# A change to a kernel

A Trainium2 kernel in raw Bass. Each change is traced through the code before it is run; then its result is given, and at the end why.

## The inputs

From the reference program:

~~~python
D_MODEL = 1024
BATCH = 1
SEQ = 256
DEPTH = 2
MIX_WIDTH = 2 * D_MODEL
RET_WIDTH = MIX_WIDTH // 4
SSD_WIDTH = MIX_WIDTH // 2
FOX_WIDTH = MIX_WIDTH // 4
RET_HEAD_DIM = 128
RET_HEADS = RET_WIDTH // RET_HEAD_DIM
SSD_HEAD_DIM = 64
SSD_HEADS = SSD_WIDTH // SSD_HEAD_DIM
SSD_GROUPS = 2
SSD_STATE = 128
CONV_K = 4
CONV_DIM = SSD_WIDTH + 2 * SSD_GROUPS * SSD_STATE
FOX_HEAD_DIM = 64
FOX_HEADS = FOX_WIDTH // FOX_HEAD_DIM
CHUNK = 128
Q_BLOCK = 128
ROPE_BASE = 10000.0
EPS = 1e-6
IN_SIZES = (RET_WIDTH, RET_WIDTH, RET_WIDTH, RET_WIDTH,
            CONV_DIM, SSD_HEADS, SSD_WIDTH,
            FOX_WIDTH, FOX_WIDTH, FOX_WIDTH, FOX_WIDTH,
            FOX_HEADS)
N_IN = sum(IN_SIZES)
IN_OFFSETS = tuple(int(v) for v in np.cumsum(IN_SIZES)[:-1])
GRID_W = 64
CTX_LEN = 256
CONV_DIM_2 = 512
CONV_K_2 = 31
MLSTM_HEADS = 4
MLSTM_DIM = 1024
MLSTM_HEAD_DIM = MLSTM_DIM // MLSTM_HEADS
MLSTM_CHUNK = 64
M_INIT = -1e30
ATTN_HEADS = 8
ATTN_KV_HEADS = 2
def setup_inputs(seed=0):
    out = dict(first_inputs(seed))
    for name, value in second_inputs(seed + 1).items():
        if name != "x":
            out[name + "_2"] = value
    return out
def setup_inputs(seed=0):
    import zlib
    import numpy as np
    out = dict(_drawn_inputs(seed))
    spreads = {}
    factors = {'norm_g': 5.324,
     'conv_b': 6.723,
     'd_skip': 9.439,
     'ssd_norm_g': 8.0,
     'b_forget': 3.666,
     'norm1_w_2': 7.552,
     'norm2_w_2': 6.51,
     'branch_gate_b_2': 8.0,
     'conv_dw_b_2': 8.0,
     'conv_ln_w_2': 8.0,
     'conv_ln_b_2': 8.0,
     'mlstm_norm_w_2': 8.0,
     'q_norm_w_2': 8.0,
     'k_norm_w_2': 8.0,
     'ffn_conv_b_2': 7.051}
    for name, (base, spread) in spreads.items():
        noise = np.random.default_rng([zlib.crc32(name.encode()), seed]).standard_normal(out[name].shape)
        drawn = base * np.exp(spread * noise) if base else spread * noise
        out[name] = jnp.asarray(drawn.astype(out[name].dtype))
    for name, factor in factors.items():
        out[name] = (out[name] * factor).astype(out[name].dtype)
    return out
~~~

## The kernel

This version passes the check below. Parts that the changes do not touch are left out, as marked.

~~~python
from contextlib import ExitStack
import numpy as np
import concourse.bass as bass
from concourse import mybir
F32 = mybir.dt.float32
F32R = mybir.dt.float32r
I32 = mybir.dt.int32
ALU = mybir.AluOpType
ACT = mybir.ActivationFunctionType
AX_X = mybir.AxisListType.X
P = 128
D = 1024
KT = D // P
SEQ = 256
CTX = 256
DEPTH = 2
EPS = 1e-6
# ... lines 18 to 26 left out
CONV_K, CONV_T = 4, 12
# ... lines 28 to 34 left out
TT = CTX + SEQ
# ... lines 36 to 38 left out
D_FF = 2816
FT = D_FF // P
# ... lines 41 to 46 left out
for _name, _n in [("ident", P), ("ones", 1), ("freq", 1), ("eps", 1), ("eps_eps", 1), ("eps64", 1), ("pick", 32), ("sign", 1), ("cneg", 1), ("blk", 2), ("rota", P), ("rotb", P),
                  ("low", P), ("up", P), ("axc", SEQ), ("axs", SEQ)]:
# ... lines 49 to 54 left out
def shape_constants():
# ... lines 56 to 71 left out
    put("low", (p[:, None] <= p[None, :]))
# ... lines 73 to 92 left out
    low = (p[:, None] <= p[None, :])
    d[:, CONST1["mask"][0]:][:, :CAUSAL] = np.concatenate([low, np.ones((P, P)), low], 1)
# ... lines 95 to 113 left out
        at = 0
# ... lines 115 to 131 left out
        at, n = SMALL[name]
# ... lines 133 to 140 left out
ADA_FIRST, ADA_BATCH, ADA_SHIFT = 4, 4, 21
# ... lines 142 to 144 left out
def conditioning_pairs():
# ... lines 146 to 155 left out
    assert len(order) == ADA_FIRST + len(hosts)
# ... lines 157 to 188 left out
def main_slots(w):
    def rows(a, l, r0, nk, c0, n):
        return a[l, r0:r0 + nk * P, c0:c0 + n].rearrange("(k p) n -> p k n", p=P)
    def out_rows(l, s, half):
        if half == 0:
            return [(KT, 0, 256, rows(w["w_out"], l, 4 * P, KT, s * 256, 256))]
        return [(4, 0, 256, rows(w["w_out"], l, r0, 4, s * 256, 256), k0) for k0, r0 in ((0, 0), (4, 12 * P))]
# ... lines 196 to 206 left out
        for part, off, n in (("fv", FV, 2), ("rq", RQ, 2), ("rk", RK, 2), ("xbc", XBC, 6), ("fq", FQ, 2), ("fk", FK, 2)):
            for s in range(n):
                yield whole((part, l, s), w["w_in"], l, off + s * 256)
        for part, s in SSD_GATES:
# ... lines 211 to 214 left out
    for l in range(DEPTH):
# ... lines 216 to 220 left out
        for part, off, n in (("mk", MK, 4), ("aq", AQ, 2), ("mq", MQ, 4), ("mv", MV, 4)):
# ... lines 222 to 229 left out
        for b, (name, nk) in enumerate((("w_conv_out_2", 4), ("w_attn_out_2", 4), ("w_mlstm_out_2", 8))):
# ... lines 231 to 242 left out
        for s in range(4):
            for part, nk in enumerate((8, 8, 6)):
                yield whole(("down", l, s, part), w["ffn_w_down_2"], l, s * 256, part * D, nk)
SPLIT_BUFS = 4
GATES_WHOLE = 3
def split_part(name):
# ... lines 249 to 252 left out
    if name[0] in ("mv", "mo") or name[0] == "bg" and 4 * name[2] + name[3] < GATES_WHOLE:
        return "back", name[1]
    if name[:2] == ("wo", 1):
        return "wo1", name[2]
    if name[:2] == ("wo", 2):
        return "wo2", name[2]
    if name[0] == "bg" and 4 * name[2] + name[3] >= GATES_WHOLE:
# ... lines 260 to 271 stand in the diff
def ring_places(names):
    kept = {name: l for l in range(DEPTH) for name in kept_slots(l)}
    order, last = list(range(RING)), [None] * RING
    places, prior, ahead_of_kept = [], [], {}
    for name in names:
        if name in kept and kept[name] not in ahead_of_kept:
            ahead_of_kept[kept[name]] = [last[r] for r in range(RING_OPEN, RING)]
            for r in range(RING_OPEN, RING):
                last[r] = ("kept", kept[name])
        r = next(r for r in order if name not in kept or r < RING_OPEN)
        places.append(r)
        prior.append(last[r])
        last[r] = name
# ... lines 285 to 293 left out
    def step(self, *names):
        self.n += 1
        for name in names:
            self.found[name] = (self.key, self.n)
        return self.sems[self.key], 1
    def wait_ge(self, sem, value):
        if self.seen.get(id(sem), 0) < value:
            self.eng.wait_ge(sem, value)
            self.seen[id(sem)] = value
def program(nc, w, out, known):
# ... lines 304 to 306 left out
    with ctx:
# ... lines 308 to 311 left out
        def under(shape, at=0):
            with ExitStack() as inner:
                if at:
                    inner.enter_context(nc.sbuf_tensor(f"ahead_{len(laid)}_{at}", [P, at], F32))
                return inner.enter_context(nc.sbuf_tensor(f"parts_{len(laid)}_{at}", shape, F32R))
        laid = [0]
        one_high, one_low = under([P, KT, SEQ], KT * SEQ), under([P, KT, SEQ])
        laid.append(1)
        h_low = under([P, KT, TT])
        hT = sb("hT", [P, KT, TT])
        laid.append(1)
        ring_low, h_keep = under([P, RING, KT * 256]), under([P, KT, TT], RING_OPEN * KT * 256)
        ring = sb("ring", [P, RING, KT * 256])
        w_high = sb("w_high", [P, SPLIT_BUFS, KT, P], F32R)
# ... lines 326 to 337 left out
            at, n = SMALL[name]
            return smalls[0:parts, at:at + n]
        dskip = small("dskip", P).rearrange("p (l t) -> p l t", l=DEPTH)
        rbias, nega = small("rbias", ROWS), small("nega", ROWS)
        mgb = small("mgb", ROWS).rearrange("p (l g) -> p l g", l=DEPTH)
        N_ARENA = 26910
        MIXED_AT, ROW_PARTS_AT = 15152, 23088
        V1_AT, RETP_AT = 4864, 25344
        CACC_AT, MQ_AT, MK_AT, AQ_AT, MO_AT, EM_AT = 2288, 4336, 8432, 16640, 18688, 24832
        MV_AT, PB_AT, FREE_AT = 12528, 20736, 19488
        laid.append(1)
        mixed_low = under([P, 16, SEQ], MIXED_AT)
        row_parts = under([P, CAUSAL], ROW_PARTS_AT)[0:ROWS, :]
        ssd_highs = under([P, 4, SEQ], V1_AT), under([P, 4, SEQ], RETP_AT)
        att_high, att_low = under([P, 4, TT], EM_AT), under([P, 4, TT], AQ_AT)
        mh_high, mh_low = (under([P, 4, TT]), under([P, 4, TT], MO_AT)), under([P, KT, TT], MQ_AT)
        h_high = {"one": one_high, "mix": under([P, KT, TT], MV_AT), "gate": under([P, KT, TT], PB_AT), "up": under([P, KT, TT], FREE_AT),
                  "down": under([P, FT, TT], FT * TT)}
        laid.append(1)
        merged_high, merged_low = (under([P, 4, TT], CACC_AT), under([P, 4, TT], AQ_AT)), under([P, KT, TT], MK_AT)
        a_parts = under([P, 2, TT])[0:ROWS, :, :]
# ... lines 359 to 364 stand in the diff
                self.at = at
            def __call__(self, *shape, parts=P):
                n = int(np.prod(shape))
                a = arena[0:parts, self.at:self.at + n]
                self.at += n
                assert self.at <= N_ARENA, self.at
                if len(shape) > 1:
# ... lines 372 to 394 left out
        assert A.at == V1_AT
# ... lines 396 to 404 left out
        assert A.at == MIXED_AT
# ... lines 406 to 410 left out
        assert A.at == ROW_PARTS_AT
# ... lines 412 to 415 left out
        assert A.at == RETP_AT
        ret_p = A(2, CAUSAL)
        A.at = RETP_AT + 4 * SEQ
# ... lines 419 to 423 left out
        assert X.at <= after_xpad
# ... lines 425 to 438 left out
        assert B.at == CACC_AT
        cacc = B(DW_T, TT)
        assert B.at == MQ_AT
        mq = B(KT, TT)
        assert B.at == MK_AT
# ... lines 444 to 446 left out
        assert mv_at == MV_AT
        assert B.at == AQ_AT
# ... lines 449 to 455 left out
        assert pb_at == PB_AT
        assert (ak_at, B.at) == (MO_AT, EM_AT)
# ... lines 458 to 465 left out
        assert M.at <= glup_at + 2 * 2 * (SEQ + DW_K - 1)
# ... lines 467 to 481 left out
        mo_low = Carve(ak_at)(4, TT)
        def m_tok(hd, t):
            return mq[:, 2 * hd + t // 2, t % 2 * M_DH:(t % 2 + 1) * M_DH]
        def mo_gate(t):
            return mo_low[:, t, :] if t < 4 else mk[:, t - 4, :]
        Ff = Carve()
        act = Ff(FT, TT)
# ... lines 489 to 495 stand in the diff
        for k in ("consts", "consts_2", "c_rows", "rows", "small", "x_in", "ctx_in", "stored"):
            sems[k] = ctx.enter_context(nc.semaphore(k))
        block = ctx.enter_context(nc.Block())
        slots = list(weight_slots(w))
        slot_of = {name: n for n, (name, _) in enumerate(slots)}
        place_of, prior_of, ahead_of_kept = ring_places([name for name, _ in slots])
        h_high["back"] = h_keep
        split_halves = [(name, j) for name, _ in slots if split_part(name) for j in range(1 if name[0] == "mg" else 2)]
        half_no = {half: n for n, half in enumerate(split_halves)}
        last_half = {split_part(name): n for n, (name, _) in enumerate(split_halves)}
        def half_size(n):
            name = split_halves[n][0]
            if name[0] == "mv":
                return KT // 2, 2 * P
            if name[0] == "bo" and name[2] < 2:
                return 4, P
            return FT - 2 * KT if name[0] == "down" and name[3] == 2 else KT, 16 if name[0] == "mg" else P
        def half_raw(n):
            (name, j), (nk, columns) = split_halves[n], half_size(n)
            if columns == 2 * P:
                return slot_view(name)[:, j * nk:(j + 1) * nk, :]
            return slot_view(name)[:, 0:nk, j * P:j * P + columns]
        def half_high(n):
            nk, columns = half_size(n)
            if columns == 2 * P:
                return w_high[:, n % SPLIT_BUFS, :, :].rearrange("p a b -> p (a b)").rearrange("p (k n) -> p k n", n=columns)
            return w_high[:, n % SPLIT_BUFS, 0:nk, 0:columns]
        def half_low(n):
            (name, j), (nk, columns) = split_halves[n], half_size(n)
            place = ring_low[:, place_of[slot_of[name]], :].rearrange("p (k n) -> p k n", k=KT)
            if columns == 2 * P:
                return place[:, j * nk:(j + 1) * nk, :]
            return place[:, 0:nk, j * P:j * P + columns]
# ... lines 529 to 531 left out
        def when(name):
            if known is None:
                return sems["pe"], 0
            key, value = known[name]
            return sems[key], value
        @block.sync
        def _(sync):
# ... lines 539 to 545 left out
            def load_slot(n):
                name, parts = slots[n]
                if prior_of[n] is not None and prior_of[n][0] == "kept":
                    kept_l = prior_of[n][1]
                    sp.wait_ge(*when(("h_high", "gate", kept_l, KT - 1)))
                    sp.wait_ge(*when(("used", ("bg", kept_l, 0, GATES_WHOLE - 1))))
                elif prior_of[n] is not None:
                    sp.wait_ge(*when(("used", prior_of[n])))
                for nk, c0, nn, src, *place in parts:
                    k0, p0, p1 = (place + [0, 0, P][len(place):])[0:3]
                    load(f"ring{place_of[n]}", slot_view(name)[p0:p1, k0:k0 + nk, c0:c0 + nn], src, ("slot", name))
# ... lines 557 to 582 left out
        def _(tensor):
# ... lines 584 to 601 left out
            def mm(o, a, b, first=True, last=True):
                return tensor.matmul(o, a, b, start=first, stop=last)
            def strip(o, wt, j, rhs, nk=KT, first=True, last=True, k0=0):
                for k in range(nk):
                    i = mm(o, wt[:, k, j * P:(j + 1) * P], rhs(k0 + k), first and k == 0, last and k == nk - 1)
                return i
            def split_strip(o, name, j, lo, low=h_low, k0=0, first=True, last=True, end=TT, high=None, parts=None):
                n = half_no[name, j]
                nk = half_size(n)[0]
                phase = split_part(name)
                parts = parts or phase
                def high_tile(k):
                    return h_high[phase[0]][:, k0 + k, lo:end] if high is None else high[k][:, lo:end]
                pe.wait_ge(*when(("w_high", n)))
                for k in range(nk):
                    pe.wait_ge(*when(("h_high",) + parts + (k0 + k,)))
                    mm(o, half_high(n)[:, k, :], high_tile(k), first and k == 0, False)
                pe.wait_ge(*when(("w_low", n)))
                for k in range(nk):
                    mm(o, half_low(n)[:, k, :], high_tile(k), False, False)
                for k in range(nk):
                    pe.wait_ge(*when(("h_low",) + parts + (k0 + k,)))
                    i = mm(o, half_high(n)[:, k, :], low[:, k0 + k, lo:end], False, last and k == nk - 1)
                return i
            def ada(n, halves=(0, 1)):
                batch, first = n // ADA_BATCH, n % ADA_BATCH * 2
                if first + halves[0] == 0:
                    unit(("ada_y", batch), ADA_BANK)
                u = ps[:, units[("ada_y", batch)], 0:256]
                last = 2 * ADA_BATCH - 1
                for m, slot in [(first + half, pair_slots(ada_pairs[n])[half]) for half in halves]:
                    pe.wait_ge(*when(("slot", slot)))
                    wt = slot_view(slot)
                    at = ADA_SHIFT - 3 * m
                    for turn in range(2):
                        for g in range(4):
                            k = 4 * turn + g
                            i = mm(u[g * 32:(g + 1) * 32, :], csel[:, k, at:at + 32], wt[:, k, :], m == 0 and turn == 0, m == last and turn == 1)
                    i.then_inc(*pe.step(("used", slot), *([("full", ("ada_y", batch))] if m == last else [])))
# ... lines 641 to 666 left out
            def first_layer(l):
# ... lines 668 to 684 left out
                def project_half(part, s, j, banks=None):
# ... lines 686 to 690 left out
                    i = split_strip(u, name, j, 0, one_low, end=SEQ)
                    i.then_inc(*pe.step(("used_half", half_no[name, j]), *([("used", name), ("full", name)] if j else [])))
# ... lines 693 to 700 left out
                def project_tok(part, n):
                    for s in range(n):
                        wt = take((part, l, s))
                        u = unit((part, l, s))
                        for b in range(2):
                            for k in range(KT):
                                pe.wait_ge(*when(("h1", l, k)))
                                i = mm(u[:, b * 256:(b + 1) * 256], h1[:, k, b * P:(b + 1) * P], wt[:, k, :], k == 0, k == KT - 1)
                            if b:
                                i.then_inc(*pe.step(("used", (part, l, s)), ("full", (part, l, s))))
# ... lines 711 to 713 left out
                wt = take(("dtf", l))
                u = unit(("dtf", l))
                for k in range(KT):
                    for g in range(0, ROWS, 32):
                        i = mm(u[g:g + 32, 0:SEQ], wt[:, k, 0:32], h1[:, k, :], k == 0, k == KT - 1)
                i.then_inc(*pe.step(("used", ("dtf", l)), ("full", ("dtf", l))))
# ... lines 720 to 802 left out
                def fox_scores(h):
# ... lines 804 to 806 left out
                    part = slice((h % 2) * 64, (h % 2 + 1) * 64)
# ... lines 808 to 818 left out
                    tensor.transpose(u[:, SEQ:CAUSAL], s[:, SEQ:CAUSAL], ident).then_inc(*pe.step(("full", ("foxt", l, h))))
# ... lines 820 to 845 left out
                def project_out(s, half, j):
# ... lines 847 to 851 left out
                    i = split_strip(u, name, j, 0, mixed_low, half * KT, end=SEQ, high=[mixed_high(half * KT + k) for k in range(KT)])
                    i.then_inc(*pe.step(("used_half", half_no[name, j]), *([("full", ("wo1", l, s, half)), ("used", name)] if j else [])))
# ... lines 854 to 886 left out
            def second_layer(l):
# ... lines 888 to 915 left out
                wt = take(("akv", l, 0))
# ... lines 917 to 923 left out
                for k in range(KT):
                    for b in range(4):
                        i = mm(u[:, b * P:(b + 1) * P], hT[:, k, b * P:(b + 1) * P], wt[:, k, P:2 * P], k + b == 0, k == KT - 1 and b == 3)
                    i.then_inc(*pe.step(("av_used", l, k), *([("full", ("av", l)), ("used", ("akv", l, 0))] if k == KT - 1 else [])))
                def project_slot(part, s, lo, branch=()):
                    name = (part, l) + branch + (s,)
                    take(name)
                    for j in range(2):
                        strip_name = (part, l) + branch + (2 * s + j,)
                        u = unit(strip_name)
                        i = split_strip(u[:, lo:TT], name, j, lo)
                        i.then_inc(*pe.step(("full", strip_name), ("used", name), ("used_half", half_no[name, j])))
# ... lines 936 to 940 left out
                def project_values(n, banks=tuple(range(8))):
# ... lines 942 to 949 left out
                    for k in range(KT):
                        pe.wait_ge(*when(("h_high", "back", l, k)))
                        pe.wait_ge(*when(("w_high", halves[k])))
                        mm(o, h_keep[:, k, at:at + P], half_high(halves[k])[:, k % 4, :], k == 0, False)
                    for k in range(KT):
                        pe.wait_ge(*when(("h_low", "back", l, k)))
                        mm(o, h_low[:, k, at:at + P], half_high(halves[k])[:, k % 4, :], False, False)
                    for k in range(KT):
                        pe.wait_ge(*when(("w_low", halves[k])))
                        i = mm(o, h_keep[:, k, at:at + P], half_low(halves[k])[:, k % 4, :], False, k == KT - 1)
                    i.then_inc(*pe.step(("full", ("mv", l, s, b2)), ("used", name), ("used_half", halves[0]), ("used_half", halves[KT - 1])))
# ... lines 961 to 965 left out
                i = split_strip(u[0:16, :], ("mg", l), 0, 0)
                i.then_inc(*pe.step(("full", ("mgraw", l)), ("used", ("mg", l)), ("used_half", half_no[("mg", l), 0])))
# ... lines 968 to 1022 left out
                def att_scores(n):
# ... lines 1024 to 1030 left out
                    for b in range(2):
                        for e in range(2):
                            part = slice(e * 64, (e + 1) * 64)
# ... lines 1034 to 1055 left out
                def project_mo(t):
# ... lines 1057 to 1060 left out
                    i = split_strip(u[:, lo:TT], name, t % 2, lo)
                    i.then_inc(*pe.step(("full", ("mo", l, t)), ("used", name), ("used_half", half_no[name, t % 2])))
                att_scores(0)
                for n in range(len(jobs)):
                    todo = quarters(n, len(jobs))
                    first = 1 if n else len(todo)
                    for quarter in todo[:first]:
                        project_values(quarter, VALUE_BANKS)
                    att_turn(n)
                    for quarter in todo[first:2]:
# ... lines 1071 to 1076 left out
                    for quarter in todo[max(first, 2):]:
# ... lines 1078 to 1150 left out
                for b, (high, low, parts) in enumerate(((ln_tiles, ln_low, ("ln", l)), (att_tiles, att_low, ("att", l)), (mh_tiles, mh_low, ("mh", l)))):
                    for s in range(4):
# ... lines 1153 to 1158 left out
                        for j in range(2):
                            u = unit(("bo", l, b, 2 * s + j))
                            i = split_strip(u[:, lo:TT], name, j, lo, low, high=high, parts=parts)
                            i.then_inc(*pe.step(("used_half", half_no[name, j]), ("full", ("bo", l, b, 2 * s + j)), ("used", name)))
                for s in range(4):
                    name = ("wo", 2, l, s, 0)
                    take(name)
                    for j in range(2):
                        u = unit(("wo2", l, 2 * s + j))
                        i = split_strip(u[:, lo:TT], name, j, lo, merged_low, high=[merged_high[k // 4][:, k % 4, :] for k in range(KT)])
                        i.then_inc(*pe.step(("used_half", half_no[name, j]), ("full", ("wo2", l, 2 * s + j)), ("used", name)))
                rotation[0] = tuple(range(8 if l else 7))
                norm(1, lo)
                for s in range(11):
                    for part in ("upa", "upg"):
                        if (part, s) != ("upa", 0):
                            project_slot(part, s, lo)
                            continue
                        wt = take((part, l, s))
                        norm_spread(1, lo)
                        for j in range(2):
                            u = unit((part, l, j))
                            for k in range(KT):
                                pe.wait_ge(*when(("h2", l, 1, k)))
                                i = mm(u[:, lo:TT], wt[:, k, j * P:(j + 1) * P], hT[:, k, lo:TT], k == 0, k == KT - 1)
                            i.then_inc(*pe.step(("full", (part, l, j)), ("used", (part, l, s))))
                for s in range(4):
                    us = [unit(("down", l, 2 * s + j)) for j in range(2)]
# ... lines 1187 to 1206 stand in the diff
            return ps[:, units[name], :]
        def full(name):
            return ("full", name)
        def read(name):
            return ("read", name)
        @block.scalar
        def _(scalar):
# ... lines 1214 to 1245 left out
            def high_parts(phase, n):
                while split_next[0] <= min(n, last_half[phase]):
# ... lines 1248 to 1250 left out
                    if m >= SPLIT_BUFS:
                        a.wait_ge(*when(("used_half", m - SPLIT_BUFS)))
                    scalar.activation(half_high(m), half_raw(m), ACT.Copy).then_inc(*a.step(("w_high", m)))
# ... lines 1254 to 1256 left out
            def first_layer(l):
# ... lines 1258 to 1357 left out
                def u_done(t):
# ... lines 1359 to 1361 left out
                    scalar.activation(mixed_high(t), mixed[:, t, :], ACT.Copy, scale=col(g1, "ssd_norm_g")[:, t:t + 1]).then_inc(*a.step(("h_high", "wo1", l, t)))
# ... lines 1363 to 1384 left out
                def mixed_highs(*tiles):
                    for t in tiles:
                        a.wait_ge(*when(("mixed", l, t)))
                        scalar.activation(mixed_high(t), mixed[:, t, :], ACT.Copy).then_inc(*a.step(("h_high", "wo1", l, t)))
# ... lines 1389 to 1429 left out
            def second_layer(l):
# ... lines 1431 to 1433 left out
                def norm(i2, lo, streams):
                    if l or i2:
                        load_root()
                    for t in range(KT):
                        if i2:
                            a.wait_ge(*when(("x2", l, 0, t)))
                            a.wait_ge(*when(("used", ("bg", l, 2, 3))))
                        elif l:
                            a.wait_ge(*when(("x2", l - 1, 1, t)))
                            a.wait_ge(*when(("used", ("upg", l - 1, 10))))
# ... lines 1444 to 1468 left out
                if l:
                    a.wait_ge(*when(full(("down", l - 1, KT - 1))))
# ... lines 1471 to 1506 left out
                for t in range(KT):
# ... lines 1508 to 1515 left out
                    if t >= 4:
                        for name in ahead_of_kept[l]:
                            a.wait_ge(*when(("used", name)))
                        for k in range(2 * t - 8, 2 * t - 6):
                            a.wait_ge(*when(("h_high", "mix", l, k)))
                            scalar.activation(h_keep[:, k, :], h_high["mix"][:, k, :].bitcast(F32), ACT.Copy).then_inc(*a.step(("h_high", "back", l, k)))
# ... lines 1522 to 1551 left out
                for n in range(len(jobs)):
# ... lines 1553 to 1555 left out
                    first = 1 if n else len(todo)
                    for quarter in todo[:first]:
                        values(quarter)
                    turned(n)
                    for quarter in todo[first:]:
# ... lines 1561 to 1620 left out
                def gates(s):
                    for j in range(2):
                        t = 2 * s + j
                        a.wait_ge(*when(("ucg", l, t)))
                        o = upc[:, s % 2, 1, j, lo:TT]
                        scalar.activation(o, o, ACT.Silu, bias=col(f"p2d_{l}", "ffn_conv_b_2")[:, FT + t:FT + t + 1]).then_inc(*a.step(("ugs", l, t)))
# ... lines 1627 to 1645 left out
                high_parts(("down", l), last_half["down", l])
# ... lines 1647 to 1649 left out
        def _(gpsimd):
            p = Steps(gpsimd, "pool", sems, found)
            gpsimd.memset(csel[:, :, :], 0.0).then_inc(*p.step("csel_zero"))
            def back_lows(l):
                first = half_no[("mv", l, 0), 0]
                for n in range(first, last_half["back", l] + 1):
                    if l and split_halves[n][0][0] == "mo" and split_halves[n][1]:
                        continue
                    p.wait_ge(*when(("w_high", n)))
                    nk = half_size(n)[0] // 2
                    for part in (slice(0, nk), slice(nk, 2 * nk)):
                        gpsimd.tensor_tensor(half_low(n)[:, part, :], half_raw(n)[:, part, :], half_high(n)[:, part, :].bitcast(F32), ALU.subtract).then_inc(*p.step(("w_low", n)))
                    if n == first + 1:
# ... lines 1663 to 1670 stand in the diff
            def angles():
                v.wait_ge(*when("small"))
                v.wait_ge(*when("cst"))
                v.wait_ge(*when("cst2"))
                vector.tensor_copy(posf, posi).then_inc(*v.step("posf"))
                v.wait_ge(*when("posf"))
                vector.tensor_scalar(ang, posf, const("freq"), None, ALU.mult, ALU.bypass).then_inc(*v.step("ang"))
                for o, off in ((sinT, 0.0), (cosT, HALF_PI)):
# ... lines 1679 to 1691 left out
                    vector.tensor_scalar(o, rem, -PI_INSIDE, None, ALU.max, ALU.bypass).then_inc(*v.step(("angle", off), "angles"))
# ... lines 1693 to 1701 left out
            def first_layer(l):
# ... lines 1703 to 1719 left out
                def weights_low(part, s, halves=(0, 1)):
                    for j in halves:
                        n = half_no[(part, l, s), j]
                        v.wait_ge(*when(("w_high", n)))
                        vector.tensor_tensor(half_low(n), half_raw(n), half_high(n).bitcast(F32), ALU.subtract).then_inc(*v.step(("w_low", n)))
                for t in range(KT):
                    v.wait_ge(*when(("h1", l, t)))
                    vector.tensor_copy(one_high[:, t, :], h1[:, t, :]).then_inc(*v.step(("h_high", "one", l, t)))
                if l == 0:
# ... lines 1729 to 1732 left out
                    vector.tensor_scalar(row_pick[:, F_ROW:32], pick[:, F_ROW:32], -1.0, None, ALU.mult, ALU.bypass).then_inc(*v.step("row_pick"))
# ... lines 1734 to 1744 left out
                vector.tensor_scalar(dt_a, dt_v, nega[:, l:l + 1], None, ALU.mult, ALU.bypass).then_inc(*v.step(("dt_a", l)))
# ... lines 1746 to 1752 left out
                vector.tensor_tensor(row_rest, dt_row[0:64], row_parts[0:64].bitcast(F32), ALU.subtract).then_inc(*v.step(("row_rest", l)))
# ... lines 1754 to 1756 left out
                vector.tensor_tensor(row_parts[0:32], row_rest[0:32], row_parts[0:32].bitcast(F32), ALU.subtract).then_inc(*v.step(("row_parts", l)))
                weights_low("rq", 0, (0,))
                v.wait_ge(*when(full(("fv", l, 1))))
                for t in range(KT):
                    v.wait_ge(*when(("h_high", "one", l, t)))
                    vector.tensor_tensor(one_low[:, t, :], h1[:, t, :], one_high[:, t, :].bitcast(F32), ALU.subtract).then_inc(*v.step(("h_low", "one", l, t)))
# ... lines 1763 to 1796 left out
                def conv(t):
# ... lines 1798 to 1800 left out
                    for k in range(CONV_K):
                        wk = col(g1, "conv_w")[:, k * CONV_T + t:k * CONV_T + t + 1]
                        x = xpad[:, t, k:k + SEQ]
                        last = (("conv", l, t),) if k == CONV_K - 1 else ()
                        if k == 0:
                            vector.tensor_scalar(xconv[:, t, :], x, wk, None, ALU.mult, ALU.bypass).then_inc(*v.step(("cv", l, t, k)))
                        else:
                            v.wait_ge(*when(("cv", l, t, k - 1)))
                            vector.scalar_tensor_tensor(out=xconv[:, t, :], in0=x, scalar=wk, in1=xconv[:, t, :], op0=ALU.mult, op1=ALU.add).then_inc(*v.step(("cv", l, t, k), *last))
# ... lines 1810 to 1843 left out
                def ssd_exponent(h):
# ... lines 1845 to 1850 left out
                    vector.tensor_scalar(ssd_e[:, h % 4, 0:SEQ], u[:, 0:SEQ], acol[:, 0, h:h + 1], 0.0, ALU.subtract, ALU.min).then_inc(*v.step())
                    vector.tensor_scalar(ssd_e[:, h % 4, SEQ:CAUSAL], u[:, SEQ:CAUSAL], acol[:, 1, h:h + 1], 0.0, ALU.subtract, ALU.min).then_inc(*v.step(("ssdd", l, h), read(("ssdb", l, h))))
# ... lines 1853 to 1865 left out
                def ssd_low(t):
                    v.wait_ge(*when(("h_high", "wo1", l, t)))
                    vector.scalar_tensor_tensor(out=mixed_low[:, t, :], in0=mixed[:, t, :], scalar=col(g1, "ssd_norm_g")[:, t:t + 1], in1=mixed_high(t).bitcast(F32), op0=ALU.mult, op1=ALU.subtract).then_inc(*v.step(("h_low", "wo1", l, t)))
# ... lines 1869 to 1881 left out
                def fox_prob(h):
# ... lines 1883 to 1887 left out
                    vector.tensor_scalar(s[:, 0:P], s[:, 0:P], fox_sum[:, hb, 0:1], None, ALU.mult, ALU.bypass).then_inc(*v.step())
                    vector.tensor_scalar(s[:, P:CAUSAL], s[:, P:CAUSAL], fox_sum[:, hb, 1:2], None, ALU.mult, ALU.bypass).then_inc(*v.step(("foxp", l, h)))
# ... lines 1890 to 1909 left out
                def mixed_lows(*tiles):
                    for t in tiles:
                        v.wait_ge(*when(("h_high", "wo1", l, t)))
                        vector.tensor_tensor(mixed_low[:, t, :], mixed[:, t, :], mixed_high(t).bitcast(F32), ALU.subtract).then_inc(*v.step(("h_low", "wo1", l, t)))
# ... lines 1914 to 1921 left out
                def weights_low_out(n):
                    n += half_no[("wo", 1, l, 0, 0), 0]
                    v.wait_ge(*when(("w_high", n)))
                    vector.tensor_tensor(half_low(n), half_raw(n), half_high(n).bitcast(F32), ALU.subtract).then_inc(*v.step(("w_low", n)))
                def add_out(s, half):
# ... lines 1927 to 1931 left out
                    for j in range(2):
                        t = 2 * s + j
                        u, x, gate = bank(("wo1", l, s, half))[:, j * SEQ:(j + 1) * SEQ], xT[:, t, :], mod1[:, l, 16 + t:17 + t]
                        last = [read(("wo1", l, s, half))] if j else []
                        if half:
                            v.wait_ge(*when(("x1", l, t, 0)))
                            vector.scalar_tensor_tensor(out=x, in0=u, scalar=gate, in1=x, op0=ALU.mult, op1=ALU.add).then_inc(*v.step(("x1", l, t), *last))
                        else:
                            vector.scalar_tensor_tensor(out=xconv[:, t, :], in0=u, scalar=gate, in1=rms1, op0=ALU.mult, op1=ALU.mult).then_inc(*v.step(("wo1_ssd", l, t), *last))
# ... lines 1941 to 1987 left out
            def second_layer(l):
# ... lines 1989 to 2029 left out
                def split_high(phase, ready, lo):
                    for t in range(KT):
                        v.wait_ge(*when(ready + (t,)))
                        vector.tensor_copy(h_high[phase][:, t, lo:TT], hT[:, t, lo:TT]).then_inc(*v.step(("h_high", phase, l, t)))
                def split_low(phase, last_use, lo):
                    for t in range(KT):
                        v.wait_ge(*when(("av_used", l, t) if phase == "mix" else full(last_use)))
                        v.wait_ge(*when(("h_high", phase, l, t)))
                        vector.tensor_tensor(h_low[:, t, lo:TT], hT[:, t, lo:TT], h_high[phase][:, t, lo:TT].bitcast(F32), ALU.subtract).then_inc(*v.step(*[("h_low", name, l, t) for name in ([phase, "back", "gate"] if phase == "mix" else [phase])]))
                def low_part(n):
                    if n <= last_half[split_part(split_halves[n][0])]:
                        v.wait_ge(*when(("w_high", n)))
                        vector.tensor_tensor(half_low(n), half_raw(n), half_high(n).bitcast(F32), ALU.subtract).then_inc(*v.step(("w_low", n)))
                norm(0, 0)
                if l:
                    v.wait_ge(*when(full(("down", l - 1, KT - 1))))
                mix_half = half_no[("cug", l, 0), 0]
                side = DW_K // 2
                first = 1 if lo else 0
                def glu(t):
                    v.wait_ge(*when(("sigg", l, t)))
                    v.wait_ge(*when(full(("cua", l, t))))
                    vector.tensor_tensor(glup[:, t, first:2, side:side + SEQ], bank(("cua", l, t))[:, lo:TT].rearrange("p (a b) -> p a b", b=SEQ), (em, dn)[t % 2][:, lo:TT].rearrange("p (a b) -> p a b", b=SEQ), ALU.mult).then_inc(*v.step(("glu", l, t), read(("cua", l, t))))
# ... lines 2053 to 2066 left out
                def gate_sums():
                    for d in range(2):
                        v.wait_ge(*when(("g_log", l, d)))
                        vector.scalar_tensor_tensor(out=g_e[:, d, :], in0=g_x[:, 2 * d + 1, :], scalar=0.0, in1=g_e[:, d, :], op0=ALU.min, op1=ALU.subtract).then_inc(*v.step(("g_lf", l, d)))
# ... lines 2071 to 2081 left out
                        vector.tensor_tensor(g_c[:, d, :], g_x[:, 2 * d, :], g_x[:, 2 * d + 1, :], ALU.subtract).then_inc(*v.step(("g_a", l, d)))
# ... lines 2083 to 2086 left out
                def gate_rows():
# ... lines 2088 to 2092 left out
                    vector.tensor_tensor(g_e[0:64], g_e[0:64], a_parts[0:64].bitcast(F32), ALU.subtract).then_inc(*v.step(("a_rest", l)))
# ... lines 2094 to 2096 left out
                    vector.tensor_tensor(a_parts[0:32], g_e[0:32], a_parts[0:32].bitcast(F32), ALU.subtract).then_inc(*v.step(("a_row", l, 0), ("a_row", l, 1)))
# ... lines 2098 to 2172 left out
                def att_prob(n):
                    h, c0, nk = jobs[n]
                    for b in range(2):
# ... lines 2176 to 2179 left out
                        vector.tensor_scalar(att_p[:, n % 2, b, 0:nk], att_p[:, n % 2, b, 0:nk], a_sum[:, at:at + 1], None, ALU.mult, ALU.bypass).then_inc(*v.step(("attp", l, n, b)))
# ... lines 2181 to 2196 left out
                def m_exponents(hd, d):
                    for s in range(4):
# ... lines 2199 to 2204 left out
                        vector.tensor_scalar(pbuf[:, d, s, a0:a1], bank(("ma", l, hd, d))[:, a0:a1], c, c, ALU.max, ALU.subtract).then_inc(*v.step(("md", l, hd, d, s), *names))
# ... lines 2206 to 2212 left out
                def m_masks(hd, d):
                    for s in range(4):
                        x = pbuf[:, d, s, s * P:(s + 1) * P]
                        v.wait_ge(*when(("mw", l, hd, d, s)))
                        if s * P >= lo:
                            vector.tensor_tensor(x, x, const("low" if d == 0 else "up"), ALU.mult).then_inc(*v.step(("mp", l, hd, d, s)))
                        else:
                            found[("mp", l, hd, d, s)] = found[("mw", l, hd, d, s)]
                def m_outs(hd, d):
                    tiles = range(lo // P, 4)
                    v.wait_ge(*when(("em", l)))
                    for t in tiles:
# ... lines 2225 to 2227 left out
                    for t in tiles:
# ... lines 2229 to 2234 left out
                    for t in tiles:
                        u, o, c = bank(("mn", l, hd, d, t))[:, 0:M_DH], m_tok(hd, t), m_r[:, d, t:t + 1]
                        names = [("mn", l, hd, d), ("mh", l, hd, d, t), read(("mn", l, hd, d, t))]
                        if d == 0:
                            vector.tensor_scalar(o, u, c, None, ALU.mult, ALU.bypass).then_inc(*v.step(*names))
# ... lines 2240 to 2261 left out
                vector.tensor_scalar(dn[:, lo:TT], bank(("lnm", l))[:, lo:TT], 1.0 / (4 * P), None, ALU.mult, ALU.bypass).then_inc(*v.step(("lnmean", l), read(("lnm", l))))
                v.wait_ge(*when(("lnmean", l)))
                for t in range(DW_T):
                    vector.tensor_tensor(cacc[:, t, lo:TT], cacc[:, t, lo:TT], dn[:, lo:TT], ALU.subtract).then_inc(*v.step(("lnc", l, t)))
# ... lines 2266 to 2278 left out
                def branch_parts(part, x, t0, high, low):
                    v.wait_ge(*when(("lnn", l, DW_T - 1)))
                    for k in range(4):
# ... lines 2282 to 2284 left out
                        vector.tensor_copy(high[:, k, lo:TT], x[:, t, lo:TT]).then_inc(*v.step(("h_high", part, l, t)))
                        v.wait_ge(*when(("h_high", part, l, t)))
                        vector.tensor_tensor(low[:, t, lo:TT], x[:, t, lo:TT], high[:, k, lo:TT].bitcast(F32), ALU.subtract).then_inc(*v.step(("h_low", part, l, t)))
                for t in range(DW_T):
                    v.wait_ge(*when(("ln", l, t)))
                    vector.tensor_copy(ln_high[:, t, lo:TT], cacc[:, t, lo:TT]).then_inc(*v.step(("h_high", "ln", l, t)))
                    v.wait_ge(*when(("h_high", "ln", l, t)))
                    vector.tensor_tensor(ln_low[:, t, lo:TT], cacc[:, t, lo:TT], ln_high[:, t, lo:TT].bitcast(F32), ALU.subtract).then_inc(*v.step(("h_low", "ln", l, t)))
                for j in range(2):
                    low_part(half_no[("bo", l, 0, 0), j])
                for t in range(KT):
                    v.wait_ge(*when(("h_high", "back", l, t)))
                    vector.tensor_copy(h_high["gate"][:, t, lo:TT], h_keep[:, t, lo:TT].bitcast(F32)).then_inc(*v.step(("h_high", "gate", l, t)))
                for b in range(3):
                    for t in range(KT):
# ... lines 2300 to 2322 left out
                        if b == 2:
                            high = merged_high[t // 4][:, t % 4, lo:TT]
                            v.wait_ge(*when(("merged", l, t)))
                            vector.tensor_copy(high, o).then_inc(*v.step(("h_high", "wo2", l, t)))
                            v.wait_ge(*when(("h_high", "wo2", l, t)))
                            vector.tensor_tensor(merged_low[:, t, lo:TT], o, high.bitcast(F32), ALU.subtract).then_inc(*v.step(("h_low", "wo2", l, t)))
# ... lines 2329 to 2346 left out
                for s in range(11):
                    for part, name in enumerate(("a", "g")):
                        for j in range(2):
                            t = 2 * s + j
                            at = part * FT + t
                            o = upc[:, s % 2, part, j, lo:TT].rearrange("p (a b) -> p a b", b=SEQ)
                            x = upad[:, s % 2, part, j, first:2, :]
# ... lines 2354 to 2363 left out
                                vector.tensor_scalar(o, x[:, :, 0:SEQ], w0, bias, ALU.mult, ALU.add).then_inc(*v.step(("uc0", l, part, t)))
                            else:
                                vector.tensor_scalar(o, x[:, :, 0:SEQ], w0, None, ALU.mult, ALU.bypass).then_inc(*v.step(("uc0", l, part, t)))
                            v.wait_ge(*when(("uc0", l, part, t)))
                            vector.scalar_tensor_tensor(out=o, in0=x[:, :, 1:SEQ + 1], scalar=w1, in1=o, op0=ALU.mult, op1=ALU.add).then_inc(*v.step(("uc1", l, part, t)))
                            v.wait_ge(*when(("uc1", l, part, t)))
                            vector.scalar_tensor_tensor(out=o, in0=x[:, :, 2:SEQ + 2], scalar=w2, in1=o, op0=ALU.mult, op1=ALU.add).then_inc(*v.step(("uc" + name, l, t)))
# ... lines 2371 to 2389 stand in the diff
                            low_part(first_half + m)
                    v.wait_ge(*when(full(("down", l, t))))
# ... lines 2392 to 2397 stand in the diff
                v.wait_ge(*when(("ugs", l, t)))
                vector.tensor_tensor(act[:, t, lo:TT], upc[:, s % 2, 0, j, lo:TT], upc[:, s % 2, 1, j, lo:TT], ALU.mult).then_inc(*v.step(("act", l, t)))
            for l in range(DEPTH):
                second_layer(l)
    return found
def quarters(n, jobs):
    at = lambda n: min(16, n * 16 // jobs + 1) if n else 0
    return list(range(at(n), at(n + 1)))
def m_sources(d, t):
    if d == 0:
        return list(range(t + 1))
    if t < 2:
# ... lines 2410 to 2441 left out
~~~

## The check

Each version is built for the chip and then run in the instruction-level simulator with its race detector on. The run must end, and the outputs must be finite and agree with the reference within bounds. A version can fail by a data race, a semaphore race, a deadlock, NaN or inf, wrong values, a read of memory that it has not written, or a refusal by the build. The simulator fills memory that was never written with NaN and refuses most reads of bytes that still belong to an earlier tile. The race detector takes semaphore waits and drains, with what follows from them, as order. Queue order serves between TensorE's matmuls and transposes, except in the row-tile case below; on another engine it does not order a compute instruction's write after an earlier compute instruction's read, whatever the distance. It also counts as data races, when nothing orders them, two engines on one PSUM bank and 32-partition quadrant, reads included; two matmuls from different row tiles of one tiling mode into one bank and quadrant; and two Pool instructions in which different Q7 cores both read or both write the same 16 partitions, the cores being counted from each operand's start partition. A wait on an engine's compute instruction covers its earlier compute instructions. Most reads of SBUF or PSUM bytes last written under another tensor's name are refused, padding included.

## Change 1, to the kernel above

~~~diff
--- before.py
+++ after.py
@@ -260,12 +260,13 @@
         return "gate", name[1]
     if name[0] == "bo":
         return "gate", name[1]
-    if name[0] == "down" and name[2]:
+    if name[0] == "down":
         return "down", name[1]
     if name[0] in ("upa", "upg") and name != ("upa", name[1], 0):
         return "up", name[1]
     return None
 RING, RING_OPEN = 5, 3
+ACT_AHEAD = 6
 def kept_slots(l):
     names = [("mq", l, 2), ("mq", l, 3)] + [(part, l, s) for part in ("mv", "mo") for s in range(4)]
     return names + [("bg", l, 0, s) for s in range(GATES_WHOLE)]
@@ -359,6 +360,7 @@
         ln_high, ln_low = mh_high[0], merged_high[0]
         laid.append(1)
         act_low = under([P, FT, TT])
+        high_ahead = under([P, ACT_AHEAD, TT], FREE_AT + KT * TT)
         arena = sb("arena", [P, N_ARENA])
         class Carve:
             def __init__(self, at=0):
@@ -489,7 +491,9 @@
         upad_flat = Ff(16 * (SEQ + 2))
         upad = upad_flat.rearrange("p (a b c d e) -> p a b c d e", a=2, b=2, c=2, d=2)
         upc = Ff(2, 2, 2, TT)
-        assert Ff.at == FREE_AT and FREE_AT + KT * TT <= N_ARENA
+        assert Ff.at == FREE_AT and FREE_AT + (KT + ACT_AHEAD) * TT <= N_ARENA
+        def act_high(t):
+            return high_ahead[:, t, :] if t < ACT_AHEAD else h_high["down"][:, t, :]
         sems = {k: ctx.enter_context(nc.semaphore(k + "_steps")) for k in ("pe", "act", "dve", "pool")}
         for r in range(RING):
             sems[f"ring{r}"] = ctx.enter_context(nc.semaphore(f"ring{r}_loaded"))
@@ -1187,20 +1191,10 @@
                     for part, nk in enumerate((8, 8, 6)):
                         wt = take(("down", l, s, part))
                         for j in range(2):
-                            if s:
-                                name = ("down", l, s, part)
-                                i = split_strip(us[j][:, lo:TT], name, j, lo, act_low, part * KT, part == 0, part == 2)
-                                names = [("used_half", half_no[name, j])] + ([("used", name)] if j else []) + ([("full", ("down", l, 2 * s + j))] if part == 2 else [])
-                                i.then_inc(*pe.step(*names))
-                                continue
-                            for k in range(nk):
-                                kk = part * 8 + k
-                                pe.wait_ge(*when(("act", l, kk)))
-                                i = mm(us[j][:, lo:TT], wt[:, k, j * P:(j + 1) * P], act[:, kk, lo:TT], kk == 0, kk == FT - 1)
-                            if part == 2:
-                                i.then_inc(*pe.step(("full", ("down", l, 2 * s + j)), ("used", ("down", l, s, part))))
-                        if part < 2 and s == 0:
-                            i.then_inc(*pe.step(("used", ("down", l, s, part))))
+                            name = ("down", l, s, part)
+                            i = split_strip(us[j][:, lo:TT], name, j, lo, act_low, part * KT, part == 0, part == 2, high=[act_high(part * KT + k) for k in range(nk)])
+                            names = [("used_half", half_no[name, j])] + ([("used", name)] if j else []) + ([("full", ("down", l, 2 * s + j))] if part == 2 else [])
+                            i.then_inc(*pe.step(*names))
             for l in range(DEPTH):
                 second_layer(l)
         def bank(name):
@@ -1663,8 +1657,16 @@
                         p.wait_ge(*when(full(("mq", l, KT - 1))))
                         p.wait_ge(*when(("h_high", "back", l, KT - 1)))
                         gpsimd.memset(mv[:, :, :, M_DH:M_DH + 1], 1.0).then_inc(*p.step(("mv_ones", l)))
+            def down_lows(l):
+                first = half_no[("down", l, 0, 0), 0]
+                for n in range(first, first + 6):
+                    p.wait_ge(*when(("w_high", n)))
+                    nk = half_size(n)[0] // 2
+                    for part in (slice(0, nk), slice(nk, 2 * nk)):
+                        gpsimd.tensor_tensor(half_low(n)[:, part, :], half_raw(n)[:, part, :], half_high(n)[:, part, :].bitcast(F32), ALU.subtract).then_inc(*p.step(("w_low", n)))
             for l in range(DEPTH):
                 back_lows(l)
+                down_lows(l)
         @block.vector
         def _(vector):
             v = Steps(vector, "dve", sems, found)
@@ -2371,19 +2373,16 @@
                     for j in range(2):
                         if s:
                             product(l, s - 1, j, lo)
+                    if l == 0 and 0 <= s - 4 < ACT_AHEAD:
+                        act_split(l, [s - 4], lo)
                 for j in range(2):
                     product(l, 10, j, lo)
+                first_half = half_no[("down", l, 1, 0), 0]
                 v.wait_ge(*when(("act", l, FT - 1)))
-                for t in range(FT):
-                    v.wait_ge(*when(("act", l, t)))
-                    vector.tensor_copy(h_high["down"][:, t, lo:TT], act[:, t, lo:TT]).then_inc(*v.step(("h_high", "down", l, t)))
-                first_half = half_no[("down", l, 1, 0), 0]
+                for t in range(0 if l else ACT_AHEAD, FT, 2):
+                    act_split(l, [t, t + 1], lo)
                 for m in range(SPLIT_BUFS):
                     low_part(first_half + m)
-                v.wait_ge(*when(full(("down", l, 1))))
-                for t in range(FT):
-                    v.wait_ge(*when(("h_high", "down", l, t)))
-                    vector.tensor_tensor(act_low[:, t, lo:TT], act[:, t, lo:TT], h_high["down"][:, t, lo:TT].bitcast(F32), ALU.subtract).then_inc(*v.step(("h_low", "down", l, t)))
                 for t in range(KT):
                     if t % 2 == 0:
                         for m in range(max(SPLIT_BUFS, 3 * t), min(3 * t + 6, 18)):
@@ -2392,6 +2391,13 @@
                     for n, (c0, st) in enumerate(streams):
                         x = xcT[:, t, c0:c0 + SEQ]
                         vector.scalar_tensor_tensor(out=x, in0=bank(("down", l, t))[:, c0:c0 + SEQ], scalar=mod2[:, l, 40 + t, st:st + 1], in1=x, op0=ALU.mult, op1=ALU.add).then_inc(*v.step(("x2", l, 1, t), read(("down", l, t))))
+            def act_split(l, tiles, lo):
+                for t in tiles:
+                    v.wait_ge(*when(("act", l, t)))
+                    vector.tensor_copy(act_high(t)[:, lo:TT], act[:, t, lo:TT]).then_inc(*v.step(("h_high", "down", l, t)))
+                for t in tiles:
+                    v.wait_ge(*when(("h_high", "down", l, t)))
+                    vector.tensor_tensor(act_low[:, t, lo:TT], act[:, t, lo:TT], act_high(t)[:, lo:TT].bitcast(F32), ALU.subtract).then_inc(*v.step(("h_low", "down", l, t)))
             def product(l, s, j, lo):
                 t = 2 * s + j
                 v.wait_ge(*when(("uca", l, t)))
~~~

### Trace

1. Hunks in order.
 - `split_part`: every `down` slot is now split, s=0 included. `ACT_AHEAD = 6`.
 - `high_ahead`: an F32R view [P, 6, TT] at `FREE_AT + KT * TT` over the arena.
 - The assert grows and `act_high(t)` is added.
 - TensorE: all `down` strips go through `split_strip` with a `high=` list. The plain fp32 s=0 path is removed.
 - Pool: `down_lows(l)` makes six `w_low` halves after `back_lows(l)`.
 - VectorE: `act_split` runs early in layer 0 for tiles 0..5 and afterwards in pairs. The separate high and low loops go, and with them `v.wait_ge(*when(full(("down", l, 1))))`.

2. Space. TT = 512, FREE_AT = 19488. `high_ahead` covers words 23584 to 23584+3072 = 26656, against N_ARENA = 26910, so 254 words (1016 bytes) remain. `h_high["down"]` starts at FT*TT = 11264 and ends at 22528, below 23584. `h_high["up"]` is 19488..23584 and only touches the new view. The names `parts_N_0` and `parts_N_23584` differ, so there is no clash. The arena itself does not grow.

3. Does `act_low` destroy something still needed? `act_low = under([P, FT, TT])` lies at arena 0..11264, exactly under `act`. The old wait on full(down, l, 1) protected TensorE's s=0 reads of raw `act`. In the new TensorE code no matmul reads `act`; all use `act_high` and `act_low`. The remaining reader is the VectorE copy, and the subtraction waits on ("h_high","down",l,t), posted by that copy. The in-place subtraction names identical elements in and out. The removed wait has no reader left to protect.

4. Early trips, layer 0. At s=4, tile 0 is split; its `product(0, 0, 0)` was issued at s=1. At s=9, tile 5 is split; it came from `product(0, 2, 1)` at s=3. Each copy waits on ("act", l, t). At s=10 the test `0 <= 6 < 6` is false. After the loop, range(6, 22, 2) covers 6..21. Layer 1 uses range(0, 22, 2), which covers 0..21. All 22 tiles get one high and one low in each layer.

5. Who used 23584..26656 before the first early write? Among them, the gate view at PB_AT is 20736..24832 and `att_high` at EM_AT is 24832..26880. TensorE reads them in the gate strips and in the b=1 `bo` strips. By s=4 VectorE has executed `product(0, 0, 0)`, which waits on `uca` and `ugs`. Those derive from up projections, which TensorE issues after `bo` and `wo2`. The Trainium skill's TensorE page says that matmuls start and complete in program order, so the TensorE reads are over. ScalarE's earlier reads there precede its `ugs` step, and VectorE's own precede instructions that it has since waited on. Lines 2329 to 2346 and 2354 to 2363 are left out, but such a result cannot exist before the projection that feeds it.

6. Do later owners lose data or race? Every word of the new view was already overwritten in layer 0 by the gate view or `att_high`, both at lo:TT. No value kept there for layer 1 could have survived the old kernel either. ScalarE in layer 1 waits full(("down", l-1, KT-1)), and VectorE does after `norm(0, 0)`. Could `norm` write there earlier? Its per-tile ScalarE work waits on ("x2", l-1, 1, t) and on the last `upg` use. Anything computed from all eight tiles follows x2 of tile 7, hence full down 7, which follows the last TensorE read of `high_ahead`. The destination of the per-tile squares is unprinted; the `upg` wait matches a write over `hT`/`h_low`.

7. Late high writes. Tile 6 starts at 14336, inside `upad` (11264..15392). Tiles 8..16 cross `upc` (15392..19488), and 16..21 reach `h_high["up"]`. Before them stands `v.wait_ge(*when(("act", l, FT - 1)))`, which covers VectorE's conv and product reads and, through `uca`/`ugs`, ScalarE's work and TensorE's last up strips. In layer 1 tiles 0..5 go to the ahead area after the same wait.

8. TensorE operands. For part 2, `half_size` gives nk = 22-16 = 6, the list has entries for tiles 16..21, and k0 = 16. `high_tile(k)` indexes the list by local k while the waits use k0+k, which agree. `part == 0` opens and `part == 2` closes each accumulation; j=0 and j=1 have separate `unit` banks. The low term reads `act_low[:, k0 + k]`, waited by h_low. Used and used_half are posted for each half.

9. Pool. `first` = half_no of (down, l, 0, 0), j 0; six consecutive halves follow the slot order s, part. nk//2 is 4, 4, 3, giving slices 0:4, 4:8 and 0:3, 3:6. Operands are SBUF, the inputs fp32 and the output F32R, and all 128 partitions, so each Q7 core keeps its own 16 partitions. Both Pool pieces share the key ("w_low", n), and `found` keeps the second value, so TensorE waits for both. ScalarE reuses the `w_high` buffer only after used_half(m-4), which follows that wait.

10. Do the halves have exactly one lower? Pool handles first..first+5. VectorE starts at half_no[("down", l, 1, 0), 0]: m 0..3, then t=0 gives 4,5, t=2 gives 6..11, t=4 gives 12..17. That is 18 halves for s=1..3, with no overlap or hole.

11. Deadlock? VectorE's `low_part(first_half + 0)` needs w_high, whose ScalarE writer waits used_half of s=0 half 2. TensorE needs h_high and h_low of tiles 0..15 by then, all issued by VectorE earlier, and w_low from Pool. For m=3 it is s=0 half 5, which needs tiles up to 21, also issued already. Pool needs only w_high from `high_parts(("down", l), last_half["down", l])`. m=4,5 need used_half of s=1 halves 0 and 1, whose lows VectorE just made. At t=2, m=11 needs half 7, the second of s=2, and banks 0 and 1 of `down` are already evacuated. Pool's `back_lows(1)` behind `down_lows(0)` concerns layer 1 work, needed only after down of layer 0. The cycle does not close in the printed lines; ScalarE lines 1627 to 1645 are left out.

12. Does splitting hurt values? s=0 becomes high·high + low·high + high·low, the scheme used for s=1..3. `act_split` is defined beside `product` before the layer loop runs, so the name resolves.

13. Weighing. The riskiest access is the early `high_ahead` write over the gate and attention views, closed by the waits of `product` on `uca` and `ugs` behind in-order TensorE work. The in-place `act_low` is closed by the removal of every TensorE read of `act`. Residual doubt sits in the unprinted ScalarE prefetch and `norm` lines. The expectation is that this version passes.

Verdict before the run: it passes the check (chance of passing: 85 in 100).

### Result

The version passed the check. It also gave the right result on a Trainium2 chip.

## Why change 1 passed

A near version read memory that it had not written, or went out of bounds:

~~~text
RuntimeError: Attempt to read data for sbuf tensor parts_6_0 (id: 60) accessed memory that's potentially conflicting with
  - arena (line 312, 
~~~

From that version to this one (the hunks that bear on the fault; 6 others are left out):

~~~diff
--- before.py
+++ after.py
@@ -363,6 +360,6 @@
         ln_high, ln_low = mh_high[0], merged_high[0]
         laid.append(1)
-        act_parts = under([P, FT, TT])
-        low_ahead = under([P, ACT_AHEAD, TT], LOW_AT)
+        act_low = under([P, FT, TT])
+        high_ahead = under([P, ACT_AHEAD, TT], FREE_AT + KT * TT)
         arena = sb("arena", [P, N_ARENA])
         class Carve:
@@ -495,8 +492,7 @@
         upad = upad_flat.rearrange("p (a b c d e) -> p a b c d e", a=2, b=2, c=2, d=2)
         upc = Ff(2, 2, 2, TT)
-        assert Ff.at == FREE_AT and LOW_AT + (ACT_AHEAD + 1) * TT <= N_ARENA
-        act_cut = arena[:, LOW_AT + ACT_AHEAD * TT:LOW_AT + (ACT_AHEAD + 1) * TT]
-        def act_low(t):
-            return low_ahead[:, t, :] if t < ACT_AHEAD else h_high["down"][:, t, :]
+        assert Ff.at == FREE_AT and FREE_AT + (KT + ACT_AHEAD) * TT <= N_ARENA
+        def act_high(t):
+            return high_ahead[:, t, :] if t < ACT_AHEAD else h_high["down"][:, t, :]
         sems = {k: ctx.enter_context(nc.semaphore(k + "_steps")) for k in ("pe", "act", "dve", "pool")}
         for r in range(RING):
@@ -1199,5 +1193,5 @@
                         for j in range(2):
                             name = ("down", l, s, part)
-                            i = split_strip(us[j][:, lo:TT], name, j, lo, act_low, part * KT, part == 0, part == 2, high=[act_parts[:, part * KT + k, :] for k in range(nk)])
+                            i = split_strip(us[j][:, lo:TT], name, j, lo, act_low, part * KT, part == 0, part == 2, high=[act_high(part * KT + k) for k in range(nk)])
                             names = [("used_half", half_no[name, j])] + ([("used", name)] if j else []) + ([("full", ("down", l, 2 * s + j))] if part == 2 else [])
                             i.then_inc(*pe.step(*names))
@@ -2398,17 +2392,16 @@
                         x = xcT[:, t, c0:c0 + SEQ]
                         vector.scalar_tensor_tensor(out=x, in0=bank(("down", l, t))[:, c0:c0 + SEQ], scalar=mod2[:, l, 40 + t, st:st + 1], in1=x, op0=ALU.mult, op1=ALU.add).then_inc(*v.step(("x2", l, 1, t), read(("down", l, t))))
+            def act_split(l, tiles, lo):
+                for t in tiles:
+                    v.wait_ge(*when(("act", l, t)))
+                    vector.tensor_copy(act_high(t)[:, lo:TT], act[:, t, lo:TT]).then_inc(*v.step(("h_high", "down", l, t)))
+                for t in tiles:
+                    v.wait_ge(*when(("h_high", "down", l, t)))
+                    vector.tensor_tensor(act_low[:, t, lo:TT], act[:, t, lo:TT], act_high(t)[:, lo:TT].bitcast(F32), ALU.subtract).then_inc(*v.step(("h_low", "down", l, t)))
             def product(l, s, j, lo):
                 t = 2 * s + j
                 v.wait_ge(*when(("uca", l, t)))
                 v.wait_ge(*when(("ugs", l, t)))
-                vector.tensor_tensor(act[:, t, lo:TT], upc[:, s % 2, 0, j, lo:TT], upc[:, s % 2, 1, j, lo:TT], ALU.mult).then_inc(*v.step(("act", l, t), ("h_high", "down", l, t)))
-            def cut_low(l, t, lo):
-                v.wait_ge(*when(("act", l, t)))
-                if t:
-                    v.wait_ge(*when(("h_low", "down", l, t - 1)))
-                cut = act_cut[:, lo:TT]
-                vector.tensor_scalar(cut.bitcast(U32), act[:, t, lo:TT].bitcast(U32), HIGH_BITS, None, ALU.bitwise_and, ALU.bypass).then_inc(*v.step(("cut", l, t)))
-                v.wait_ge(*when(("cut", l, t)))
-                vector.tensor_tensor(act_low(t)[:, lo:TT], act[:, t, lo:TT], cut, ALU.subtract).then_inc(*v.step(("h_low", "down", l, t)))
+                vector.tensor_tensor(act[:, t, lo:TT], upc[:, s % 2, 0, j, lo:TT], upc[:, s % 2, 1, j, lo:TT], ALU.mult).then_inc(*v.step(("act", l, t)))
             for l in range(DEPTH):
                 second_layer(l)
~~~

The likeliest break is TensorE's read of the high operand. `act` belongs to `arena`, and `product` writes it under that name. The split matmuls here read their operands through F32R views, and the check refuses such a matmul's read of bytes last written under another tensor's name.

This version passes `high=[act_high(part * KT + k) for k in range(nk)]`. `act_split` fills those tiles with `tensor_copy(act_high(t)[:, lo:TT], ...)` through the same views, and only that copy posts ("h_high","down",l,t). `act_low` is likewise written and read as one view. Each tile's copy has finished reading `act` before the in-place subtraction overwrites it.

The near version made `act_parts` the view at word 0 and passed `high=[act_parts[:, part * KT + k, :] ...]`. Its `product` wrote `act` and itself posted ("h_high","down",l,t), and no printed line wrote `act_parts`. Counting `laid` gives six entries there, hence `parts_6_0`, the tensor the message names as conflicting with `arena`. The message does not name the instruction; the first matmul on that view is the likely one.

Dropping the wait on full(("down", l, 1)) is safe, because no `down` matmul reads `act` any more.

The trace in hindsight. The forecast was right. Steps 3 and 8 carried it: no matmul reads `act`, and the list index and the waits agree at nk = 6, k0 = 16. One sentence of step 8 is false: used_half is posted for each half, but ("used", name) only with j = 1, by `([("used", name)] if j else [])`. That is what the ring place needs, since both halves must have been read, so the verdict does not change. The recount agrees: 26656 of 26910 words, `upad` ending at 15392, 18 VectorE halves, and the used_half waits on halves 2 and 5 counted from s=0 and half 7 counted from s=1, each four halves back. Missing is the naming question that sank the near version: who wrote each matmul operand under its own view. Step 2 compares view names only for clashes. Steps 5, 6 and 11 leaned on left-out lines; the pass settles, for the simulator, their doubts about `norm`, the gate reads and the ScalarE prefetch.

To carry over. When a change gives a matmul a view with a tensor name of its own over shared arena bytes, find the instruction that writes those bytes under that same name and posts the semaphore awaited; a write through the arena's own name does not satisfy this check.
